# A change to a kernel

A Trainium2 kernel in raw Bass. Each change is traced through the code before it is run; then its result is given, and at the end why.

## The inputs

From the reference program:

~~~python
D_MODEL = 2048
BATCH = 1
SEQ = 256
DEPTH = 1
CHUNK = 64
QBLOCK = 128
EPS = 1e-6
MLA_HEADS = 8
MLA_NOPE = 128
MLA_ROPE = 64
MLA_V = 128
MLA_QK = MLA_NOPE + MLA_ROPE
Q_LORA = 512
KV_LORA = 256
ROPE_THETA = 10000.0
DSA_HEADS = 8
DSA_HD = 128
IDX_HEADS = 16
IDX_HD = 64
DSA_TOPK = 256
REL_BUCKETS = 32
REL_MAX_DIST = 128
PEER_HEADS = 8
PEER_NKEYS = 128
PEER_EXPERTS = PEER_NKEYS * PEER_NKEYS
PEER_DKEY = 256
PEER_TOPK = 16
MIX_WIDTH = MLA_HEADS * MLA_V + DSA_HEADS * DSA_HD
IN_SPLITS = (Q_LORA, KV_LORA, MLA_ROPE,
             DSA_HEADS * DSA_HD, DSA_HEADS * DSA_HD, DSA_HEADS * DSA_HD,
             IDX_HEADS * IDX_HD, IDX_HD, IDX_HEADS)
IN_WIDTH = sum(IN_SPLITS)
IN_OFFSETS = tuple(int(o) for o in np.cumsum(IN_SPLITS)[:-1])
kernel_name = "hybrid_mla_dsa_peer_block"
_drawn_inputs = setup_inputs
def setup_inputs(seed: int = 0) -> dict:
    key = jax.random.key(seed)
    ks = jax.random.split(key, 20)
    f32 = jnp.float32
    def nrm(k, shape, scale):
        return jax.random.normal(k, shape, f32) * scale
    def gain(k, shape):
        return 1.0 + 0.01 * jax.random.normal(k, shape, f32)
    return {
        "x": nrm(ks[0], (BATCH, SEQ, D_MODEL), 1.0),
        "g_attn": gain(ks[1], (DEPTH, D_MODEL)),
        "w_in": nrm(ks[2], (DEPTH, D_MODEL, IN_WIDTH), D_MODEL ** -0.5),
        "g_cq": gain(ks[3], (DEPTH, Q_LORA)),
        "g_ckv": gain(ks[4], (DEPTH, KV_LORA)),
        "w_uq": nrm(ks[5], (DEPTH, Q_LORA, MLA_HEADS * MLA_QK), Q_LORA ** -0.5),
        "w_ukv": nrm(ks[6], (DEPTH, KV_LORA, MLA_HEADS * (MLA_NOPE + MLA_V)), KV_LORA ** -0.5),
        "g_mla_q": gain(ks[7], (DEPTH, MLA_QK)),
        "g_mla_k": gain(ks[8], (DEPTH, MLA_QK)),
        "g_dsa_q": gain(ks[9], (DEPTH, DSA_HD)),
        "g_dsa_k": gain(ks[10], (DEPTH, DSA_HD)),
        "rel_bias": nrm(ks[11], (REL_BUCKETS, DSA_HEADS), 0.5),
        "w_o": nrm(ks[12], (DEPTH, MIX_WIDTH, D_MODEL), MIX_WIDTH ** -0.5),
        "g_ffn": gain(ks[13], (DEPTH, D_MODEL)),
        "w_pq": nrm(ks[14], (DEPTH, D_MODEL, PEER_HEADS * PEER_DKEY), D_MODEL ** -0.5),
        "sub_keys": nrm(ks[15], (DEPTH, PEER_HEADS, 2, PEER_NKEYS, PEER_DKEY // 2), (PEER_DKEY // 2) ** -0.5),
        "u_tab": nrm(ks[16], (DEPTH, PEER_EXPERTS, D_MODEL), D_MODEL ** -0.5),
        "v_tab": nrm(ks[17], (DEPTH, PEER_EXPERTS, D_MODEL), PEER_HEADS ** -0.5),
    }
def setup_inputs(seed=0):
    import zlib
    import numpy as np
    out = dict(_drawn_inputs(seed))
    spreads = {}
    factors = {'g_cq': 8.0,
     'g_ckv': 7.848,
     'g_mla_q': 8.0,
     'g_mla_k': 8.0,
     'g_dsa_q': 41.918,
     'g_dsa_k': 42.111,
     'g_ffn': 24.16,
     'rel_bias': 6.302}
    for name, (base, spread) in spreads.items():
        noise = np.random.default_rng([zlib.crc32(name.encode()), seed]).standard_normal(out[name].shape)
        drawn = base * np.exp(spread * noise) if base else spread * noise
        out[name] = __import__('jax').numpy.asarray(drawn.astype(out[name].dtype))
    for name, factor in factors.items():
        out[name] = (out[name] * factor).astype(out[name].dtype)
    return out
~~~

## The kernel

This version passes the check below. Parts that the changes do not touch are left out, as marked.

~~~python
import math
from contextlib import ExitStack
import concourse.bass as bass
import numpy as np
from concourse import mybir
def build_block(nc, io):
    F32 = mybir.dt.float32
    F32R = mybir.dt.float32r
    U32 = mybir.dt.uint32
    BF16 = mybir.dt.bfloat16
    ALU = mybir.AluOpType
    ACT = mybir.ActivationFunctionType
    AX = mybir.AxisListType.X
    ds = bass.ds
    P = 128
    SEQ, D = io["x"].shape
    TT = SEQ // P
    KD = D // P
    IN_W = io["w_in"].shape[1]
    QL, CKV, ROPE = 512, 256, 64
    NH, NOPE, HD = 8, 128, 128
# ... lines 22 to 24 left out
    TOPK, NKEY = 16, 128
# ... lines 26 to 28 left out
    O_QD = O_KR + ROPE
    O_KD = O_QD + NH * HD
# ... lines 31 to 34 left out
    assert O_WI + IH == IN_W
    UNIT = 1024
    SKEW = 16
# ... lines 38 to 40 left out
    LAST_W = IN_W - 512 * (N_IN - 1)
    U_IN, U_WO, U_PQ = 8 * N_IN, 8 * (D // 512), 2 * 16
    NX = 4
    XW = D // NX
    B_IN = 0
# ... lines 46 to 61 stand in the diff
        def sem(name):
            return ctx.enter_context(nc.semaphore(name))
        with ExitStack() as split_ctx:
            def split_sb(name, shape):
                return split_ctx.enter_context(nc.sbuf_tensor(name, shape, F32R))
            hT_hi = split_sb("hT_hi", [P, KD, SEQ])
            hT_lo = split_sb("hT_lo", [P, KD, SEQ])
            whi = [split_sb(f"w_hi{i}", [P, PIECE]) for i in range(NPART)]
            wlo = [split_sb(f"w_lo{i}", [P, PIECE]) for i in range(NPART)]
        late = sb("late", [P, 2 * KD * SEQ + 2 * NPART * PIECE])
        acts = sb("acts", [P, NKEY * SEQ])
        raw_all = sb("raw", [P, NRAW * UNIT])
        raw = [raw_all[:, UNIT * i:UNIT * i + UNIT] for i in range(NRAW)]
        ident = sb("ident", [P, P])
# ... lines 76 to 78 left out
        slotT = sb("slotT", [P, 3, N_DN])
# ... lines 80 to 83 left out
        ps = ctx.enter_context(nc.psum_tensor("ps", [P, 8, 512], F32))
# ... lines 85 to 92 left out
        rs_row = early[:, 1280:1280 + N_DN]
        krot = early[:, 0:512]
        gelu_buf = [early[:, 1024 + N_DN * i:1024 + N_DN * i + N_DN] for i in range(2)]
        def region(at, n):
            return acts[:, at:at + n]
# ... lines 98 to 117 left out
        assert A_TAIL + 1024 <= NKEY * SEQ
        rope_tmp = [proj[0][:, 256 * i:256 * i + 256] for i in range(3)] + [proj[1][:, 0:256], proj[1][:, 256:320]]
        relu_buf = [proj[i][:, 0:512] for i in range(2)]
        work = [region(A_WU + 9728 + 256 * b, 256) for b in range(TT)]
# ... lines 122 to 125 left out
        xs = [region(D * b, D) for b in range(TT)]
        xn = [region(TT * D + D * b, D) for b in range(TT)]
        A_X2 = A_WU
        x2 = [region(A_X2 + D * b, D) for b in range(TT)]
        x2n = [region(D * b, D) for b in range(TT)]
        A_QR = TT * D
# ... lines 132 to 138 stand in the diff
        assert A_ROW + D <= NKEY * SEQ
        hF = region(A_HF, KD * N_DN).rearrange("p (k t) -> p k t", k=KD)
        hs = [region(A_HS + D * i, D) for i in range(2)]
# ... lines 142 to 155 stand in the diff
        score = [region(A_SCORE + 2048 * b, 2048).rearrange("p (c n) -> p c n", c=16) for b in range(TT)]
        A_SLOT = A_TK
        slot = region(A_SLOT, 3 * SEQ).rearrange("p (f s) -> p f s", f=3)
        h_score = region(A_TK + 768, 256).rearrange("p (f n) -> p f n", f=2)
        cand = region(A_TK + 1024, 256)
        pick = early[:, 512:1024].rearrange("p (f k j) -> p f k j", f=2, k=TOPK)
        pair16 = lambda at: region(A_TK + 1280 + at, 32).rearrange("p (f j) -> p f j", f=2)
        top_v, top_iu, top_i, c_digit_u, c_digit = pair16(0), pair16(32).bitcast(U32), pair16(64), pair16(96).bitcast(U32), pair16(128)
        c_v, c_iu = region(A_TK + 1440, 16), region(A_TK + 1456, 16).bitcast(U32)
        gate_sum = region(A_TK + 1472, 32).rearrange("p (f j) -> p f j", f=2)
        hot_tables = [at.bitcast(BF16).rearrange("p (f t n) -> p f t n", f=4, t=4) for at in (early[:, 0:1024], region(A_TK, 1024))]
        hot0, hot1 = [at[:, 0:3] for at in hot_tables], [at[:, 3] for at in hot_tables]
        gate_part = [region(A_TK + 1024 + N_DN * i, N_DN) for i in range(2)] + [slotT[:, 2, :]]
# ... lines 169 to 178 stand in the diff
        ss_h = stat[:, 16:80].rearrange("p (b k h) -> p b k h", b=TT, k=4)
        rs_h = stat[:, 80:144].rearrange("p (b k h) -> p b k h", b=TT, k=4)
        j_max, j_nmax = stat[:, 144:176], stat[:, 176:208]
        j_sum, j_rec = stat[:, 208:240], stat[:, 240:272]
        top8 = stat[:, 272:280]
# ... lines 184 to 187 left out
        xT_in = [sem(f"xT_in{i}") for i in range(KD // 2)]
# ... lines 189 to 202 left out
        slotT_mm, slotT_done, ones_set, applied = sem("slotT_mm"), sem("slotT_done"), sem("ones_set"), sem("applied")
        gelu_done, hot_eq, hot_done, gate_mm, gated = sem("gelu_done"), sem("hot_eq"), sem("hot_done"), sem("gate_mm"), sem("gated")
        unit_in = [sem(f"unit_in{i}") for i in range(NRING)]
        row_in = [sem(f"row_in{i}") for i in range(NROW)]
        unit_used, row_used = sem("unit_used"), sem("row_used")
        hF_done, rs_mm, rs_row_done, hF_raw, gain_row_in, hs_ready, idx_ready = sem("hF_done"), sem("rs_mm"), sem("rs_row_done"), sem("hF_raw"), sem("gain_row_in"), sem("hs_ready"), sem("idx_ready")
        hs_in, idx_in, gsp_in, mask_set, acc_set, turn_kept = sem("hs_in"), sem("idx_in"), sem("gsp_in"), sem("mask_set"), sem("acc_set"), sem("turn_kept")
        lent_in, acc_sum, warm_set = sem("lent_in"), sem("acc_sum"), sem("warm_set")
        gsp_ready, a_done, w_ready, acc_in = sem("gsp_ready"), sem("a_done"), sem("w_ready"), sem("acc_in")
        pair_mm, outT_done, outT_mm = sem("pair_mm"), sem("outT_done"), sem("outT_mm")
        out_ready, out_sent = sem("out_ready"), sem("out_sent")
# ... lines 214 to 252 left out
        SELECT_AT = 38
# ... lines 254 to 270 left out
            return 4 + k % NT
        def norm_chunk(nth, k):
            return ps[:, norm_bank(k), 0:SEQ] if nth else xT[:, k, :]
        HEAD_ORDER = [(h + 6) % NH for h in range(NH)]
        N_AHEAD = 3
# ... lines 276 to 284 stand in the diff
        block = ctx.enter_context(nc.Block())
        def width(n):
            return LAST_W if isinstance(n, int) and n == N_IN - 1 else 512
        @block.sync
        def _(sp):
            def load(u, j, src):
                if not (isinstance(u, int) and u < NRAW):
                    sp.wait_ge(lo_done, u * 2 - 2 * (NRAW - 1))
                dst = raw[j % NRAW][:, 0:src.free_size()]
                if len(src.shape) == 3:
                    dst = dst.rearrange("p (k n) -> p k n", k=src.shape[1])
                sp.dma_start(dst, src).then_inc(raw_ready[j % NRAW], 16)
            win = io["w_in"].rearrange("(k p) n -> p k n", p=P)
            for n in range(8):
                k = slice(2 * n, 2 * n + 2)
                if n:
                    sp.dma_start(xT[:, k, :], io["xT"][:, k, :]).then_inc(xT_in[n], 16)
                load(n, n, win[:, k, 0:512])
            sp.dma_start(ident[:, :], io["ident"]).then_inc(const_in, 16)
            sp.dma_start(eps[:, :], io["eps"]).then_inc(const_in, 16)
# ... lines 305 to 325 left out
            for j in range(2):
                sp.wait_ge(lo_done, 2 * (B_U + 2 * j + 1) - 2 * (NRAW - 1))
                sp.dma_start(ring[j], u_unit(j)).then_inc(unit_in[j], 16)
            sp.wait_ge(piece_used, 2 * B_U)
            for j in range(2, NRING):
                sp.dma_start(ring[j], u_unit(j)).then_inc(unit_in[j], 16)
            with sp.Fori(1, NKEY // NRING) as i:
                for j in range(0, NRING, 2):
                    sp.wait_ge(unit_used, i * NRING + (j + 1 - NRING))
                    sp.dma_start(ring[j], u_unit(i * NRING + j)).then_inc(unit_in[j], 16)
            def v_units(i):
                for j in range(0, NRING, 2):
                    sp.wait_ge(unit_used, i * NRING + (NKEY + j + 1 - NRING))
                    sp.dma_start(ring[j], io["v_tab"][ds(i * (NRING * P) + j * P, P), :]).then_inc(unit_in[j], 16)
# ... lines 340 to 362 stand in the diff
        def _(pool):
            pool.dma_start(acts[0:32, A_BIAS:A_BIAS + 512], io["bucket_hot"]).then_inc(hot_in, 16)
            pool.dma_start(acts[0:32, A_BIAS + 512:A_BIAS + 520], io["rel_bias"]).then_inc(hot_in, 16)
            pool.wait_ge(piece_used, 1)
            pool.dma_start(iota[:, :], io["iota"]).then_inc(mask_in, 16)
            pool.dma_start(early[:, 1280:1408], io["rope_tab"]).then_inc(mask_in, 16)
            pool.dma_start(early[:, 512:1024], io["chunk_mask"]).then_inc(mask_in, 16)
            pool.dma_start(early[:, 1408:1536], io["rope_gain"].to_broadcast([P, 128])).then_inc(mask_in, 16)
            x_cols, x_rows = acts[:, 0:TT * D].rearrange("p (b d) -> p b d", b=TT), io["x"].rearrange("(b p) d -> p b d", p=P)
            for n in range(NX):
                pool.wait_ge(piece_used, 2 * n + 2)
                cols = slice(n * XW, n * XW + XW)
                pool.dma_start(x_cols[:, :, cols], x_rows[:, :, cols]).then_inc(x_in[n], 16)
            for i in range(6):
                pool.wait_ge(piece_used, 10 + 4 * i)
                dst, src, k = (w_uq, io["w_uq"], i) if i < 4 else (w_ukv, io["w_ukv"], i - 4)
                pool.dma_start(dst[:, k, :], src[k * P:k * P + P, :]).then_inc(wu_in, 16)
            pool.wait_ge(vec_ready, 1)
            pool.wait_ge(piece_used, 48)
            pool.dma_start(io["bias_scratch"], acts[0:8, A_VEC:A_VEC + 512].unsqueeze(1).to_broadcast([8, SKEW, 512])).then_inc(vec_out, 16)
            pool.wait_ge(vec_out, 16)
            for b in range(TT):
                for p in range(0, P, SKEW):
                    first = SEQ - 1 - b * P - p
                    src = bass.AP(io["bias_scratch"].tensor, first, [[511, SKEW], [512 * SKEW, NH], [1, SEQ]])
                    pool.dma_start(bias[b][p:p + SKEW], src).then_inc(bias_in, 16)
            pool.wait_ge(logit_mm, 8)
            pool.dma_start(acts[:, A_X2:A_X2 + TT * D].rearrange("p (b d) -> p b d", b=TT), io["x"].rearrange("(b p) d -> p b d", p=P)).then_inc(x_back, 16)
            pool.wait_ge(ylo_done, 8)
            pool.dma_start(subk, io["sub_keys"]).then_inc(subk_in, 16)
            pool.dma_start(row[0], io["g_row"].to_broadcast([P, D])).then_inc(gain_row_in, 16)
            pool.wait_ge(x2_done, 16)
            pool.dma_start(io["x2_scratch"].rearrange("(b p) d -> p b d", p=P), acts[:, A_X2:A_X2 + TT * D].rearrange("p (b d) -> p b d", b=TT)).then_inc(x2_stored, 16)
            pool.wait_ge(x2_stored, 16)
            def gather(n):
# ... lines 398 to 400 left out
                    pool.wait_ge(piece_used, 2 * B_U)
                table = io["u_rows"] if n < N_OWN else io["v_tab"]
                k = n % N_OWN
                if n >= NROW:
# ... lines 405 to 419 stand in the diff
            gathers(0, 1)
            pool.wait_ge(hs_ready, 2)
            for i in range(2):
                pool.dma_start(hs[i][helpers, :], hs[i][lenders[i], :]).then_inc(hs_in, 16)
            gathers(1, NROW)
            pool.wait_ge(score_done, 2 * NH)
            pool.memset(region(A_ONES, A_SCORE - A_ONES), 1.0).then_inc(ones_set, 1)
            gathers(NROW, NROW + 8)
            pool.wait_ge(slot_ready, NH)
            pool.memset(region(A_SCORE, 2048), 1.0).then_inc(ones_set, 1)
            gathers(NROW + 8, NROW + 24)
# ... lines 431 to 448 stand in the diff
            def link(*ins):
                for i in ins:
                    i.then_inc(act_chain, 1)
                links[0] += len(ins)
# ... lines 453 to 459 left out
            def norm_square(nth, xs, junk_to, b, n):
# ... lines 461 to 464 left out
                cols = slice(n * XW, n * XW + XW)
                nc.scalar.activation(junk_to[b][:, cols], xs[b][:, cols], ACT.Square, accum_out=ss_part[:, b, n:n + 1]).then_inc(x_sq, 1)
            def norm_root(nth):
                act.wait_ge(x_sum, nth + 1)
                nc.scalar.activation(rs_x, ss_x, ACT.Sqrt, bias=eps[:, :], scale=1.0 / D).then_inc(x_root, 1)
# ... lines 470 to 483 left out
            def side_out(x, dst, src, func=ACT.Copy, scale=1.0):
                act.wait_ge(side_mm, x + 1)
                nc.scalar.activation(dst, src, func, scale=scale).then_inc(side_done, 1)
            squares_so_far = [0]
            def sum_squares(b, kind, h):
                src = (qm_h[b][:, h, :], kv_h[b][:, h, 0:NOPE], proj[b][:, O_QD + h * HD:O_QD + h * HD + HD], proj[b][:, O_KD + h * HD:O_KD + h * HD + HD])[kind]
# ... lines 490 to 492 left out
                nc.scalar.activation(junk[:, 0:src.free_size()], src, ACT.Square, accum_out=ss_h[:, b, kind, h:h + 1]).then_inc(sq_done, 1)
            def exps(j):
                S = P * (JOBS[j][2] + 1)
                act.wait_ge(logit_done, j + 1)
                for hh in range(2):
                    part = logit[j % 2][:, hh * S:hh * S + S]
                    ins = nc.scalar.activation(part, part, ACT.Exp, bias=j_nmax[:, 2 * j + hh:2 * j + hh + 1],
                                               accum_out=j_sum[:, 2 * j + hh:2 * j + hh + 1])
                ins.then_inc(exp_done, 1)
            def probT_out(j):
                S = P * (JOBS[j][2] + 1)
# ... lines 504 to 513 left out
            act.dma_start(xT[:, 0:2, :], io["xT"][:, 0:2, :]).then_inc(xT_in[0], 16)
            act.dma_start(gains[:, :], io["gains"]).then_inc(gain_in, 16)
# ... lines 516 to 532 left out
            for s in range(SLOTS):
                split_hi(16 + s, s, width(W_IN_ORDER[s // 8 + 2]) if s < 8 * (N_IN - 2) else PIECE)
                if s in FIRST_AT:
                    for k in range(2 * FIRST_AT.index(s), 2 * FIRST_AT.index(s) + 2):
                        act.wait_ge(piece_used, 16 * (N_IN - 1) + k + 1)
                        nc.scalar.activation(hT_hi[:, k, :], y_first[:, k, :], ACT.Copy).then_inc(first_hi, 1)
# ... lines 539 to 573 left out
                for c in range(2 * (s - 1 - DOTS_AT), 2 * (s - 1 - DOTS_AT) + 2):
                    if 0 <= c < DOTS:
                        S = P * (c // (IH // 2) + 1)
# ... lines 577 to 615 left out
            def queries_out(c):
                act.wait_ge(piece_used, 2 * (B_PQ + PQ_UNITS.index((c, 1))) + 2)
                nc.scalar.activation(qr[:, c, :], ps[:, c % 2, 0:SEQ], ACT.Copy).then_inc(qr_done, 1)
# ... lines 619 to 636 left out
            def gelu(c):
                act.wait_ge(unit_used, c + 1)
                dst = acts_c[c]
                if c >= FIRST_G:
                    dst = gelu_buf[c % 2]
                    if c >= FIRST_G + 2:
                        act.wait_ge(applied, c - FIRST_G - 1)
                nc.scalar.activation(dst, ps[:, c % 4, 0:N_DN], ACT.Gelu).then_inc(gelu_done, 1)
# ... lines 645 to 655 left out
            scale_after = {group_chunk(g) - 1: g for g in range(N_GRP)}
            def odd_unit(c):
                act.wait_ge(unit_used, c + 1 - NRING)
                src = io["u_tab"] if c < NKEY else io["v_tab"]
                act.dma_start(ring[c % NRING], src[c % NKEY * P:c % NKEY * P + P, :]).then_inc(unit_in[c % NRING], 16)
            for c in range(NKEY):
                gelu(c)
                if c % 2:
                    odd_unit(c + NRING)
                if c == FIRST_G - 4:
                    act.wait_ge(slot_ready, TT * NH)
                    nc.scalar.activation(slot[:, 2, :], slot[:, 2, :], ACT.Exp).then_inc(cexp_done, 1)
                if c in scale_after:
                    hot_scale(scale_after[c])
                if c == WEIGH_AT - 2:
                    act.wait_ge(row_used, N_OWN)
                    nc.scalar.activation(a_sel, a_sel, ACT.Gelu).then_inc(a_done, 1)
            for c in range(NKEY + 1, 2 * NKEY - NRING, 2):
                odd_unit(c + NRING)
            for p in range(KD // 2):
                act.wait_ge(pair_mm, p + 1)
                nc.scalar.activation(outT[:, 2 * p:2 * p + 2, :], ps[:, pair_bank(p), 0:2 * N_DN].rearrange("p (k t) -> p k t", k=2),
                                     ACT.Copy).then_inc(outT_done, 1)
        @block.vector
        def _(dve):
# ... lines 681 to 695 left out
            def norm_sum(nth):
                dve.wait_ge(x_sq, 2 * NX * (nth + 1))
                V.tensor_reduce(ss_x, ss_part, AX, ALU.add).then_inc(x_sum, 1)
# ... lines 699 to 701 left out
            def norm_lo(nth, gain, k):
                dve.wait_ge(hThi_done, nth * KD + k + 1)
                V.scalar_tensor_tensor(hT_lo[:, k, :], norm_chunk(nth, k), gains[:, gain + k:gain + k + 1],
                                       hT_hi[:, k, :].bitcast(F32), ALU.mult, ALU.subtract).then_inc(hTlo_done, 1)
# ... lines 706 to 709 left out
            for u in range(16):
# ... lines 711 to 713 left out
                if u == 9:
                    dve.wait_ge(vec_mm, 1)
                    V.tensor_copy(acts[0:8, A_VEC:A_VEC + 512], ps[0:8, 7, :]).then_inc(vec_ready, 1)
# ... lines 717 to 740 left out
            def rotated_keys(b):
# ... lines 742 to 746 left out
                V.tensor_tensor(krot.rearrange("p (h d) -> p h d", h=NH), rot.unsqueeze(1).to_broadcast([P, NH, ROPE]), per_head(b, 1, ROPE), ALU.mult).then_inc(tok_ready, 1)
            def score_keys(c):
                b, pr = c // (IH // 2), c % (IH // 2)
                S = P * (b + 1)
                acc = work[b][:, 0:S]
# ... lines 752 to 770 left out
            def logits(j):
                g, pr, b = JOBS[j]
                S = P * (b + 1)
# ... lines 774 to 777 left out
                for hh in range(2):
                    h = 2 * pr + hh
                    add = bias[b][:, h, 0:S] if g else chunk_mask[:, b, 0:S]
# ... lines 781 to 783 left out
                V.tensor_reduce(j_nmax[:, 2 * j:2 * j + 2], logit[j % 2][:, 0:2 * S].rearrange("p (h s) -> p h s", h=2), AX, ALU.max, negate=True).then_inc(logit_done, 1)
            def normalise(j):
                S = P * (JOBS[j][2] + 1)
# ... lines 787 to 792 left out
            def y_lo(j):
# ... lines 794 to 796 left out
                V.tensor_tensor(hT_lo[:, k:k + 2, b * P:b * P + P], ps[:, 7, 0:256].rearrange("p (h t) -> p h t", h=2),
                                hT_hi[:, k:k + 2, b * P:b * P + P].bitcast(F32), ALU.subtract).then_inc(ylo_done, 1)
            def residual(i):
# ... lines 800 to 805 left out
                for b in range(TT):
                    cols = x2[b][:, n * 512:n * 512 + 512]
                    V.tensor_tensor(cols, ps[:, 2 * (i % 2) + b, :], cols, ALU.add).then_inc(x2_done, 1)
            for s in range(SLOTS):
                split_lo(16 + s, s, width(W_IN_ORDER[s // 8 + 2]) if s < 8 * (N_IN - 2) else PIECE)
                if s in FIRST_AT:
                    for k in range(2 * FIRST_AT.index(s), 2 * FIRST_AT.index(s) + 2):
                        dve.wait_ge(first_hi, k + 1)
                        V.tensor_tensor(hT_lo[:, k, :], y_first[:, k, :], hT_hi[:, k, :].bitcast(F32), ALU.subtract).then_inc(first_lo, 1)
                if s == 2:
                    dve.wait_ge(c_root, 2)
                    link(V.reciprocal(rs_c, rs_c))
                    for b in range(TT):
                        V.tensor_scalar(proj[b][:, O_CQ:O_CQ + QL], proj[b][:, O_CQ:O_CQ + QL], rs_c[:, b:b + 1], None, ALU.mult).then_inc(cn_done, 1)
                        V.tensor_scalar(proj[b][:, O_CKV:O_CKV + CKV], proj[b][:, O_CKV:O_CKV + CKV], rs_c[:, 2 + b:3 + b], None, ALU.mult).then_inc(cn_done, 1)
                if s == 4:
                    dve.wait_ge(mask_in, 64)
                for b in range(TT):
                    if s == ROOT_AT[b]:
                        dve.wait_ge(sq_done, 16 * (b + 1))
                        V.tensor_scalar(ss_h[:, b, 1, :], ss_h[:, b, 1, :], ss_kr[:, b:b + 1], None, ALU.add).then_inc(ss_done, 1)
                    if s == ROOT_AT[b] + 1:
# ... lines 828 to 831 left out
                        V.tensor_tensor(kn, kn, per_head(b, 1, NOPE), ALU.mult).then_inc(tok_ready, 1)
# ... lines 833 to 853 left out
                turn = s - SELECT_AT
# ... lines 855 to 860 left out
                if 0 <= turn - 4 * TT < TT:
                    b = turn - 4 * TT
                    S = P * (b + 1)
# ... lines 864 to 871 left out
                if s in (ROOT2_AT, ROOT2_AT + 1):
                    b = s - ROOT2_AT
                    kd = proj[b][:, O_KD:O_VD].rearrange("p (h d) -> p h d", h=NH)
                    V.tensor_tensor(kd, kd, per_head(b, 3, HD), ALU.mult).then_inc(tok_ready, 1)
# ... lines 876 to 901 left out
            norm_los(3)
            split_lo(B_PQ + 3, 3)
            norm_sum(1)
            norm_reciprocal(1)
            dve.wait_ge(rs_ready, 2)
# ... lines 907 to 921 stand in the diff
                V.tensor_tensor(hF[:, k:k + 4, :], hF[:, k:k + 4, :], rs_row.unsqueeze(1).to_broadcast([P, 4, N_DN]), ALU.mult).then_inc(hF_done, 1)
            steps = [0]
            def step(*ins):
                ins[-1].then_inc(head_step, 1)
                steps[0] += 1
                dve.wait_ge(head_step, steps[0])
            def top_k(b, hp, between=lambda: None):
                i, to = NH * b + hp, TOPK * (NH * b + HEAD_ORDER[hp])
                dve.wait_ge(score_done, TT * hp + b + 1)
                halves = [h_score[:, f, :] for f in range(2)]
                step(V.tensor_copy(h_score, region(A_SCORE + 256 * i, 256).rearrange("p (f n) -> p f n", f=2)))
# ... lines 933 to 959 left out
                step(V.tensor_tensor(pick, c_digit.unsqueeze(3).to_broadcast([P, 2, TOPK, TOPK]),
                                     iota[:, 0:TOPK].unsqueeze(1).unsqueeze(1).to_broadcast([P, 2, TOPK, TOPK]), ALU.is_equal))
                between()
                step(V.tensor_tensor(pick, pick, top_i.unsqueeze(2).to_broadcast([P, 2, TOPK, TOPK]), ALU.mult))
                between()
                for f in range(2):
                    V.tensor_reduce(slot[:, f, to:to + TOPK], pick[:, f], AX, ALU.add)
                V.tensor_scalar(slot[:, 2, to:to + TOPK], c_v, c_v[:, 0:1], None, ALU.subtract).then_inc(slot_ready, 1)
                dve.wait_ge(slot_ready, i + 1)
            rows_done = [0]
            def next_row(count=1):
                for n in range(rows_done[0], rows_done[0] + count):
# ... lines 972 to 979 stand in the diff
                        dve.wait_ge(row_used, n)
                        V.scalar_tensor_tensor(acc, row[n % NROW], w_sp[:, n - N_OWN:n - N_OWN + 1], acc, ALU.mult, ALU.add).then_inc(row_used, 1)
                    rows_done[0] += 1
            lo_halves = [2 * 8]
            def weights_low():
                if lo_halves[0] < 2 * U_PQ:
                    split_lo_half(B_PQ + lo_halves[0] // 2, lo_halves[0] // 2, lo_halves[0] % 2)
                    lo_halves[0] += 1
            def row_numbers(hp):
                h = HEAD_ORDER[hp]
                cols = slice(TOPK * h, TOPK * h + TOPK)
                V.scalar_tensor_tensor(idx[:, cols], slot[:, 0, cols], float(NKEY), slot[:, 1, cols], ALU.mult, ALU.add).then_inc(idx_ready, 1)
# ... lines 992 to 994 left out
                weights_low()
                weights_low()
            while lo_halves[0] < 2 * U_PQ:
                weights_low()
# ... lines 999 to 1005 stand in the diff
            for hp in range(N_AHEAD, NH):
                top_k(0, hp)
                row_numbers(hp)
                next_row(2)
            for hp in range(NH):
                top_k(1, hp)
                next_row(2)
            next_row(2)
            def hots(g):
                if g >= 2:
                    dve.wait_ge(gate_mm, g - 1)
                for f, dst in ((1, hot1[g % 2]), (0, hot0[g % 2][:, 2])):
                    ins = V.tensor_tensor(dst, iota[:, :].unsqueeze(1).to_broadcast([P, 4, P]),
                                          slotT[:, f, 4 * g:4 * g + 4].unsqueeze(2).to_broadcast([P, 4, P]), ALU.is_equal)
                ins.then_inc(hot_eq, 1)
            gates_made, applies_made = [0], [0]
            def gate(g):
                if g == 0:
                    dve.wait_ge(ones_set, 3)
                    dve.wait_ge(gelu_done, FIRST_G)
                dve.wait_ge(gate_mm, g + 1)
                if applies_made[0]:
                    dve.wait_ge(applied, applies_made[0])
                a = acts_e[:, :, 4 * g:4 * g + 4].rearrange("p e t -> p t e")
                V.tensor_tensor(a, a, ps[:, 4 + g % 2, :].rearrange("p (t e) -> p t e", t=4), ALU.mult).then_inc(gated, 1)
                gates_made[0] += 1
            def apply(c):
                dve.wait_ge(gelu_done, c + 1)
                if c == FIRST_G:
# ... lines 1035 to 1037 left out
                V.tensor_tensor(acts_c[c], acts_c[c], gelu_buf[c % 2], ALU.mult).then_inc(applied, 1)
                applies_made[0] += 1
            dve.wait_ge(cexp_done, 1)
            gates = slot[:, 2, :].rearrange("p (h j) -> p h j", j=TOPK)
            link(V.tensor_reduce(gate_sum[:, 0, :], gates, AX, ALU.add))
            link(V.reciprocal(gate_sum[:, 1, :], gate_sum[:, 0, :]))
            V.tensor_tensor(gates, gates, gate_sum[:, 1, :].unsqueeze(2).to_broadcast([P, TT * NH, TOPK]), ALU.mult).then_inc(slot_done, 1)
            dve.wait_ge(slot_done, 1)
# ... lines 1046 to 1053 stand in the diff
                link(V.tensor_copy(gate_bf, gate_part[2]))
# ... lines 1055 to 1070 stand in the diff
                        hots(g + 1)
                else:
# ... lines 1073 to 1084 stand in the diff
                    V.tensor_scalar(acc, acc, own_row, None, ALU.mult).then_inc(acc_set, 1)
                    dve.wait_ge(w_ready, 1)
                    dve.wait_ge(acc_set, 1)
                if c > WEIGH_AT and c % 2:
# ... lines 1089 to 1106 stand in the diff
                dve.wait_ge(outT_mm, p + 1)
                cols = slice(256 * p, 256 * p + 256)
                for part in range(2):
                    rows = x_rest[part].shape[0]
                    V.tensor_tensor(o_rest[part][:, cols], ps[0:rows, pair_bank(p), 256 * part:256 * part + 256], x_rest[part][:, cols], ALU.add).then_inc(out_ready, 1)
        @block.tensor
        def _(pe):
            mm = nc.tensor.matmul
            def norm_transpose(k):
                if k >= NT:
                    pe.wait_ge(hTlo_done, KD + k + 1 - NT)
                for b in range(TT):
                    ins = nc.tensor.transpose(ps[:, norm_bank(k), b * P:b * P + P], x2[b][:, k * P:k * P + P], ident[:, :])
# ... lines 1120 to 1142 left out
            def up_projection(g):
# ... lines 1144 to 1149 left out
                src, w, ks = (cqT, w_uq[:, :, n * 512:n * 512 + 512], 4) if n < 3 else (ckvT, w_ukv[:, :, (n - 3) * 512:(n - 3) * 512 + 512], 2)
# ... lines 1151 to 1153 left out
            def indexer_dots(c):
                b, pr = c // (IH // 2), c % (IH // 2)
                S = P * (b + 1)
# ... lines 1157 to 1162 left out
            def products(j):
                g, pr, b = JOBS[j]
                S = P * (b + 1)
# ... lines 1166 to 1209 left out
            mm(ps[0:8, 7, :], acts[0:32, A_BIAS + 512:A_BIAS + 520], acts[0:32, A_BIAS:A_BIAS + 512], start=True, stop=True).then_inc(vec_mm, 1)
# ... lines 1211 to 1299 left out
            for pair in range(NH):
                for r in range(4):
                    if pair and r < 2:
                        pe.wait_ge(qr_done, 2 * pair + r - 1)
                    for half in range(2):
                        if not pair:
                            pe.wait_ge(hTlo_done, KD + 8 * (r // 2) + 4 * half + 4)
# ... lines 1307 to 1316 left out
            def u_chunk(i, q):
                if not (isinstance(i, int) and i == 0):
                    pe.wait_ge(gelu_done, i * 4 + (q - 3))
                elif q == 2:
                    pe.wait_ge(score_done, 2 * NH)
                pe.wait_ge(unit_in[q], i * 16 + 16)
                for k in range(KD):
                    ins = mm(ps[:, q, 0:N_DN], ring[q][:, k * P:k * P + P], hF[:, k, :], start=k == 0, stop=k == KD - 1)
                ins.then_inc(unit_used, 1)
# ... lines 1326 to 1331 left out
            def gate_group(g, par, first):
                if not first:
                    pe.wait_ge(gated, g - 1)
                pe.wait_ge(hot_done, g * 12 + 12)
                for k in range(4):
                    for part in range(3):
                        ins = mm(ps[:, 4 + par, k * P:k * P + P], hot1[par][:, k, :], hot0[par][:, part, k, :], start=part == 0, stop=part == 2)
                ins.then_inc(gate_mm, 1)
            FG = FIRST_G // 4
            for q in range(4):
                u_chunk(0, q)
            with pe.Fori(1, FG) as i:
                for q in range(4):
                    u_chunk(i, q)
# ... lines 1346 to 1358 stand in the diff
                for part, t0, rows in ((0, N_DN - P, P), (1, 0, N_DN - P)):
                    for k in range(2):
                        at = 256 * part + P * k
                        ins = nc.tensor.transpose(ps[0:rows, pair_bank(p), at:at + P], outT[:, 2 * p + k, t0:t0 + rows], ident[:, :])
                ins.then_inc(outT_mm, 1)
            def v_chunk(i, q, first=False, last=False):
                pe.wait_ge(unit_in[q], i * 16 + (16 * NKEY // NRING + 16))
                for k in range(KD):
                    if first and k == 8:
                        pe.wait_ge(gelu_done, NKEY)
                    at = N_DN * (k % 2)
                    ins = mm(ps[:, pair_bank(k // 2), at:at + N_DN], ring[q][:, k * P:k * P + P], acts[:, ds(i * (4 * N_DN) + q * N_DN, N_DN)],
# ... lines 1371 to 1375 left out
                if not last:
                    ins.then_inc(unit_used, 1)
            v_chunk(0, 0, first=True)
            pe.wait_ge(applied, NKEY - FIRST_G)
# ... lines 1380 to 1394 left out
def shape_constants(seq):
# ... lines 1396 to 1404 left out
    made = {
        "ident": np.eye(128), "iota": np.tile(np.arange(128), (128, 1)), "eps": np.full((128, 1), 1e-6),
# ... lines 1407 to 1409 left out
def kernel(**inputs):
# ... lines 1411 to 1431 left out
    io = {n[3:]: nc.dram_tensor(n, v.shape, _mybir.dt.from_np(v.dtype), kind="ExternalInput").ap() for n, v in arrays.items()}
    io["out"] = nc.dram_tensor("out_0", (seq, d), f32, kind="ExternalOutput").ap()
    io["x2_scratch"] = nc.dram_tensor("x2_scratch", (seq, d), f32, kind="Internal").ap()
    io["bias_scratch"] = nc.dram_tensor("bias_scratch", (8, 16, 512), f32, kind="Internal").ap()
# ... lines 1436 to 1438 left out
~~~

## The check

Each version is built for the chip and then run in the instruction-level simulator with its race detector on. The run must end, and the outputs must be finite and agree with the reference within bounds. A version can fail by a data race, a semaphore race, a deadlock, NaN or inf, wrong values, a read of memory that it has not written, or a refusal by the build. The simulator fills memory that was never written with NaN and refuses most reads of bytes that still belong to an earlier tile.

## Change 1, to the kernel above

~~~diff
--- before.py
+++ after.py
@@ -46,16 +46,15 @@
     B_WO = B_IN + U_IN
     B_PQ = B_WO + U_WO
     B_U = B_PQ + U_PQ
-    SHARE = 4
-    N_SP = P - P // SHARE
+    N_SP, N_HELP, N_SLOT, N_TURN = 100, 25, 4, 24
     N_DN = SEQ - N_SP
     NRING, NROW = 4, 5
     N_PICK = NH * TOPK
-    N_OWN = N_PICK * N_SP // P
-    N_TURN = N_PICK - N_OWN
+    N_OWN = N_PICK - N_TURN
+    N_LENT = N_SLOT * N_TURN
     N_GRP = N_DN // 4
-    FIRST_G = NKEY - 2 * N_GRP
-    assert N_OWN == (SHARE - 1) * N_TURN and N_DN % 4 == 0 and FIRST_G % 4 == 0
+    FIRST_G = NKEY - 2 * N_GRP - 2
+    assert N_SP == N_SLOT * N_HELP and N_SP + N_HELP <= P and N_LENT <= N_OWN and N_DN % 4 == 0 and FIRST_G % 4 == 0
     with ExitStack() as ctx:
         def sb(name, shape, dt=F32):
             return ctx.enter_context(nc.sbuf_tensor(name, shape, dt))
@@ -132,7 +131,7 @@
         qr = region(A_QR, 16 * SEQ).rearrange("p (c t) -> p c t", c=16)
         A_SUBK = A_X2 + TT * D
         subk = region(A_SUBK, 16 * NKEY).rearrange("p (c n) -> p c n", c=16)
-        A_HF = NKEY * N_DN
+        A_HF = max(NKEY * N_DN, A_SUBK + 16 * NKEY + TT * 2048)
         A_HS = A_HF + KD * N_DN
         A_ACC = A_HS + 2 * D
         A_ROW = A_ACC + D
@@ -142,14 +141,15 @@
         acc = region(A_ACC, D)
         acc_copy = region(A_HF, D)
         lent = hs[1]
-        lenders, helpers = [slice(i, P, SHARE) for i in range(SHARE - 1)], slice(SHARE - 1, P, SHARE)
+        lenders, helpers = [slice(N_HELP * i, N_HELP * i + N_HELP) for i in range(N_SLOT)], slice(N_SP, N_SP + N_HELP)
+        owners, others = slice(0, N_SP), slice(N_SP, P)
         row = [region(A_ROW, D)] + [late[:, (2 + i) * D:(3 + i) * D] for i in range(4)]
         ring = [raw_all[:, 2 * UNIT * i:2 * UNIT * i + 2 * UNIT] for i in range(2)] + [late[:, 2 * UNIT * i:2 * UNIT * i + 2 * UNIT] for i in range(2)]
         idx = sel[:, 0:N_PICK].bitcast(U32)
         w_sp = sel[:, N_PICK:2 * N_PICK]
         a_sel = sel[:, 2 * N_PICK:2 * N_PICK + N_OWN]
         own_row, help_count = sel[:, 2 * N_PICK + N_OWN:2 * N_PICK + N_OWN + 1], sel[:, 2 * N_PICK + N_OWN + 1:2 * N_PICK + N_OWN + 2]
-        A_SCORE = NKEY * N_DN - TT * 2048
+        A_SCORE = A_HF - TT * 2048
         A_TK = A_ROW + D
         assert A_TK + 1504 <= NKEY * SEQ
         A_ONES = FIRST_G * N_DN
@@ -169,10 +169,11 @@
         gate_bf = region(A_TK + 1344, N_DN // 2).bitcast(BF16)
         acts_c = [region(N_DN * c, N_DN) for c in range(NKEY)]
         acts_e = region(0, NKEY * N_DN).rearrange("p (e t) -> p e t", t=N_DN)
+        X_CHUNKS = -(-2 * D // N_DN)
+        A_OUT = X_CHUNKS * N_DN
         x_rest = [acts[0:P, 0:D], acts[0:N_DN - P, D:2 * D]]
-        o_rest = [acts[0:P, 26 * N_DN:26 * N_DN + D], acts[0:N_DN - P, 26 * N_DN + D:26 * N_DN + 2 * D]]
-        outT = region(52 * N_DN, KD * N_DN).rearrange("p (k t) -> p k t", k=KD)
-        assert 2 * D <= 26 * N_DN
+        o_rest = [acts[0:P, A_OUT:A_OUT + D], acts[0:N_DN - P, A_OUT + D:A_OUT + 2 * D]]
+        outT = region(2 * A_OUT, KD * N_DN).rearrange("p (k t) -> p k t", k=KD)
         ss_x, rs_x = stat[:, 0:2], stat[:, 2:4]
         ss_c, rs_c = stat[:, 4:8], stat[:, 8:12]
         ss_kr = stat[:, 12:14]
@@ -276,9 +277,9 @@
         WEIGH_AT = NKEY - 6
         PACE_FROM, PACE_TO = NKEY - 11, 2 * NKEY - 6
         def group_chunk(g):
-            if g < 2:
-                return FIRST_G + 2 + g
-            return FIRST_G + 2 * g
+            if g == 0:
+                return FIRST_G + 3
+            return FIRST_G + 2 + 2 * g
         PQ_UNITS = [(2 * (u // 4) + u % 2, u // 2 % 2) for u in range(U_PQ)]
         def pair_bank(p):
             return (p + 4) % 8
@@ -340,23 +341,22 @@
             with sp.Fori(0, 8) as i:
                 v_units(i)
             sp.wait_ge(x2_stored, 16)
-            sp.wait_ge(unit_used, NKEY + 26)
+            sp.wait_ge(unit_used, NKEY + X_CHUNKS)
             for n in range(8):
                 v_units(8 + n)
                 cols = slice(512 * (n // 2), 512 * (n // 2) + 512)
-                rows = helpers if n % 2 else slice(P, SEQ)
+                rows = others if n % 2 else slice(P, SEQ)
                 sp.dma_start(x_rest[n % 2][:, cols], io["x2_scratch"][rows, cols]).then_inc(x2_back, 16)
             with sp.Fori(16, NKEY // NRING) as i:
                 v_units(i)
             sp.wait_ge(acc_sum, 1)
-            for rows in lenders:
-                sp.dma_start(io["out"][rows, :], acc[rows, :]).then_inc(out_sent, 16)
+            sp.dma_start(io["out"][owners, :], acc[owners, :]).then_inc(out_sent, 16)
             for n in range(4):
                 sp.wait_ge(out_ready, 4 * n + 4)
                 cols = slice(n * 512, n * 512 + 512)
                 sp.dma_start(io["out"][P:SEQ, cols], o_rest[0][:, cols]).then_inc(out_sent, 16)
-                sp.dma_start(io["out"][helpers, cols], o_rest[1][:, cols]).then_inc(out_sent, 16)
-            sp.wait_ge(out_sent, 16 * (8 + SHARE - 1))
+                sp.dma_start(io["out"][others, cols], o_rest[1][:, cols]).then_inc(out_sent, 16)
+            sp.wait_ge(out_sent, 16 * 9)
             sp.wait_ge(x2_stored, 16)
             sp.wait_ge(vec_out, 16)
         @block.gpsimd
@@ -405,15 +405,17 @@
                     pool.wait_ge(row_used, n + 1 - NROW)
                 if n >= N_OWN:
                     pool.wait_ge(unit_used, PACE_FROM + (n - N_OWN) * (PACE_TO - PACE_FROM) // N_OWN)
-                pool.indirect_dma_start(row[n % NROW], None, table, bass.IndirectOffsetOnAxis(ap=idx[:, k:k + 1], axis=0)).then_inc(row_in[n % NROW], 16)
+                parts = slice(0, N_SP + N_HELP if k < N_LENT else N_SP)
+                pool.indirect_dma_start(row[n % NROW][parts, :], None, table, bass.IndirectOffsetOnAxis(ap=idx[parts, k:k + 1], axis=0)).then_inc(row_in[n % NROW], 16)
             def lend_picks(h):
                 pool.wait_ge(idx_ready, N_AHEAD + h)
-                at = N_OWN + TOPK * (h % 2)
-                pool.dma_start(idx[helpers, TOPK * h:TOPK * h + TOPK], idx[lenders[h // 2], at:at + TOPK]).then_inc(idx_in, 16)
-                pool.wait_ge(idx_in, 16 * (h + 1))
+                for at in range(TOPK * h, TOPK * h + TOPK, 8):
+                    rows, src = lenders[at // N_TURN], N_OWN + at % N_TURN
+                    pool.dma_start(idx[helpers, at:at + 8], idx[rows, src:src + 8]).then_inc(idx_in, 16)
+                pool.wait_ge(idx_in, 32 * (h + 1))
             def gathers(first, end):
                 for n in range(first, end):
-                    if n < N_OWN and n % TOPK == 0:
+                    if n < N_LENT and n % TOPK == 0:
                         lend_picks(n // TOPK)
                     gather(n)
             pool.dma_start(acc, io["x2_scratch"][0:P, :]).then_inc(acc_in, 16)
@@ -431,18 +433,20 @@
             pool.wait_ge(slot_ready, 2 * NH)
             pool.memset(region(A_SCORE + 2048, 2048), 1.0).then_inc(ones_set, 1)
             gathers(NROW + 24, N_TURN + 2 * NROW)
+            pool.wait_ge(row_used, N_TURN)
+            pool.dma_start(hs[0][helpers, :], hs[0][lenders[2], :]).then_inc(hs_in, 16)
+            gathers(N_TURN + 2 * NROW, N_TURN + 3 * NROW)
             pool.wait_ge(gsp_ready, 1)
             for i, rows in enumerate(lenders):
                 pool.dma_start(w_sp[helpers, N_TURN * i:N_TURN * i + N_TURN], w_sp[rows, N_OWN:N_PICK]).then_inc(gsp_in, 16)
-            pool.wait_ge(row_used, N_TURN)
-            pool.dma_start(hs[0][helpers, :], hs[0][lenders[2], :]).then_inc(hs_in, 16)
-            gathers(N_TURN + 2 * NROW, N_OWN + N_TURN + 2 * NROW)
-            for i in range(2):
+            gathers(N_TURN + 3 * NROW, 2 * N_TURN + 2 * NROW)
+            pool.wait_ge(row_used, 2 * N_TURN)
+            pool.dma_start(hs[1][helpers, :], hs[1][lenders[3], :]).then_inc(hs_in, 16)
+            gathers(2 * N_TURN + 2 * NROW, N_OWN + N_TURN + 2 * NROW)
+            for i in range(N_SLOT):
                 pool.wait_ge(turn_kept, i + 1)
                 pool.dma_start(lent[lenders[i], :], acc_copy[helpers, :]).then_inc(lent_in, 16)
-                gathers(N_OWN + (i + 1) * N_TURN + 2 * NROW, min(N_OWN + (i + 2) * N_TURN + 2 * NROW, 2 * N_OWN))
-            pool.wait_ge(row_used, 2 * N_OWN)
-            pool.dma_start(lent[lenders[2], :], acc[helpers, :]).then_inc(lent_in, 16)
+                gathers(min(N_OWN + (i + 1) * N_TURN + 2 * NROW, 2 * N_OWN), min(N_OWN + (i + 2) * N_TURN + 2 * NROW, 2 * N_OWN))
         @block.scalar
         def _(act):
             links = [0]
@@ -907,15 +911,11 @@
             V.memset(ones, 1.0)
             for b in range(TT):
                 V.tensor_scalar(diag[b], ident[:, :], rs_x[:, b:b + 1], None, ALU.mult).then_inc(diag_done, 1)
-            n0 = P // SHARE
             for k in range(0, KD, 4):
-                V.tensor_tensor(hF[:, k:k + 4, 0:n0], hT_hi[:, k:k + 4, helpers].bitcast(F32), hT_lo[:, k:k + 4, helpers].bitcast(F32), ALU.add)
-                V.tensor_tensor(hF[:, k:k + 4, n0:N_DN], hT_hi[:, k:k + 4, P:SEQ].bitcast(F32), hT_lo[:, k:k + 4, P:SEQ].bitcast(F32),
-                                ALU.add).then_inc(hF_raw, 1)
+                V.tensor_tensor(hF[:, k:k + 4, :], hT_hi[:, k:k + 4, N_SP:SEQ].bitcast(F32), hT_lo[:, k:k + 4, N_SP:SEQ].bitcast(F32), ALU.add).then_inc(hF_raw, 1)
                 split_lo(B_PQ + 4 + k // 4, k // 4)
             dve.wait_ge(rs_mm, 1)
-            V.tensor_copy(rs_row[:, 0:n0], ps[:, 6, helpers])
-            V.tensor_copy(rs_row[:, n0:N_DN], ps[:, 6, P:SEQ]).then_inc(rs_row_done, 1)
+            V.tensor_copy(rs_row, ps[:, 6, N_SP:SEQ]).then_inc(rs_row_done, 1)
             dve.wait_ge(rs_row_done, 1)
             dve.wait_ge(hF_raw, 4)
             for k in range(0, KD, 4):
@@ -972,8 +972,8 @@
                     dve.wait_ge(row_in[n % NROW], 16 * (n // NROW + 1))
                     if n < N_OWN:
                         turn = n // N_TURN
-                        if n % N_TURN == 0:
-                            dve.wait_ge(hs_in, 32 if turn < 2 else 48)
+                        if n % N_TURN == 0 and turn < N_SLOT:
+                            dve.wait_ge(hs_in, 16 * max(2, turn + 1))
                         V.scalar_tensor_tensor(row[n % NROW], row[n % NROW], 1.0, hs[turn % 2], ALU.mult, ALU.mult,
                                                accum_out=a_sel[:, n:n + 1]).then_inc(row_used, 1)
                     else:
@@ -999,7 +999,7 @@
             dve.wait_ge(gain_row_in, 16)
             for i in range(2):
                 V.scalar_tensor_tensor(hs[i], x2[0], rs_x[:, 0:1], row[0], ALU.mult, ALU.mult).then_inc(hs_ready, 1)
-            V.tensor_reduce(help_count, ident[:, helpers], AX, ALU.add).then_inc(mask_set, 1)
+            V.tensor_reduce(help_count, ident[:, others], AX, ALU.add).then_inc(mask_set, 1)
             dve.wait_ge(mask_set, 1)
             V.tensor_scalar(own_row, help_count, -1.0, 1.0, ALU.mult, ALU.add).then_inc(mask_set, 1)
             dve.wait_ge(hs_ready, 2)
@@ -1046,8 +1046,8 @@
             V.tensor_copy(w_sp, slot[:, 2, 0:N_PICK]).then_inc(gsp_ready, 1)
             next_row(2)
             dve.wait_ge(slotT_mm, TT)
-            n0 = P // SHARE
-            V.tensor_copy(slotT[:, :, 0:n0], ps[:, 6, 0:384].rearrange("p (f t) -> p f t", f=3)[:, :, helpers]).then_inc(slotT_done, 1)
+            n0 = P - N_SP
+            V.tensor_copy(slotT[:, :, 0:n0], ps[:, 6, 0:384].rearrange("p (f t) -> p f t", f=3)[:, :, others]).then_inc(slotT_done, 1)
             V.tensor_copy(slotT[:, :, n0:N_DN], ps[:, 7, 0:384].rearrange("p (f t) -> p f t", f=3)).then_inc(slotT_done, 1)
             dve.wait_ge(slotT_done, TT)
             for part in range(2):
@@ -1055,16 +1055,14 @@
                 link(V.tensor_copy(gate_part[part], gate_bf))
                 link(V.tensor_tensor(gate_part[2], gate_part[2], gate_part[part], ALU.subtract))
             hots(0)
-            hots(1)
             apply(FIRST_G)
             apply(FIRST_G + 1)
             next_row()
-            gate(0)
-            hots(2)
+            hots(1)
             apply(FIRST_G + 2)
             next_row()
-            gate(1)
-            g = 2
+            gate(0)
+            g = 1
             for c in range(FIRST_G + 4, NKEY):
                 if c % 2 == 0:
                     if g + 1 < N_GRP:
@@ -1073,12 +1071,12 @@
                     gate(g)
                     g += 1
                 apply(c - 1)
-                if rows_done[0] < N_OWN and c % 16 != 15:
-                    next_row()
+                if rows_done[0] < N_OWN:
+                    next_row(2 if c % 16 == 0 else 1)
                 if c == WEIGH_AT:
                     assert rows_done[0] == N_OWN
                     dve.wait_ge(a_done, 1)
-                    dve.wait_ge(gsp_in, 48)
+                    dve.wait_ge(gsp_in, 16 * N_SLOT)
                     V.tensor_tensor(w_sp[:, 0:N_OWN], a_sel, w_sp[:, 0:N_OWN], ALU.mult).then_inc(w_ready, 1)
                     dve.wait_ge(acc_in, 16)
                     dve.wait_ge(mask_set, 2)
@@ -1089,18 +1087,19 @@
                     next_row()
             assert g == N_GRP
             apply(NKEY - 1)
-            for turn in range(3):
+            dve.wait_ge(unit_used, NKEY)
+            for turn in range(N_SLOT):
                 next_row(N_OWN + (turn + 1) * N_TURN - rows_done[0])
-                if turn < 2:
-                    dve.wait_ge(unit_used, NKEY)
-                    dve.wait_ge(row_used, N_OWN + (turn + 1) * N_TURN)
-                    if turn:
-                        dve.wait_ge(lent_in, 16 * turn)
-                    V.tensor_copy(acc_copy, acc).then_inc(turn_kept, 1)
-                    dve.wait_ge(turn_kept, turn + 1)
-                    V.tensor_scalar(acc, acc, own_row, None, ALU.mult).then_inc(acc_set, 1)
-                    dve.wait_ge(acc_set, turn + 2)
-            dve.wait_ge(lent_in, 48)
+                dve.wait_ge(row_used, N_OWN + (turn + 1) * N_TURN)
+                if turn:
+                    dve.wait_ge(lent_in, 16 * turn)
+                V.tensor_copy(acc_copy, acc).then_inc(turn_kept, 1)
+                dve.wait_ge(turn_kept, turn + 1)
+                V.tensor_scalar(acc, acc, own_row, None, ALU.mult).then_inc(acc_set, 1)
+                dve.wait_ge(acc_set, turn + 2)
+            next_row(2 * N_OWN - rows_done[0])
+            dve.wait_ge(row_used, 2 * N_OWN)
+            dve.wait_ge(lent_in, 16 * N_SLOT)
             V.tensor_tensor(acc, acc, lent, ALU.add).then_inc(acc_sum, 1)
             dve.wait_ge(x2_back, 128)
             for p in range(KD // 2):
@@ -1346,13 +1345,16 @@
             slot_transposes()
             for q in range(4):
                 u_chunk(FG, q)
-                if q >= 2:
-                    gate_group(q - 2, q - 2, True)
-            with pe.Fori(FG + 1, NKEY // 4) as i:
+            gate_group(0, 0, True)
+            for q in range(4):
+                u_chunk(FG + 1, q)
+                if q % 2 == 0:
+                    gate_group(1 + q // 2, 1 - q // 2, q == 0)
+            with pe.Fori(FG + 2, NKEY // 4) as i:
                 for q in range(4):
                     u_chunk(i, q)
                     if q % 2 == 0:
-                        gate_group(i * 2 + (q // 2 - 2 * FG), q // 2, False)
+                        gate_group(i * 2 + (q // 2 - 2 * FG - 1), 1 - q // 2, False)
             pe.wait_ge(gated, N_GRP)
             def out_transposes(p):
                 pe.wait_ge(outT_done, p + 1)
~~~

### Trace

1. Hunks in order.
 - Constants: N_SP 96→100, N_HELP=25, N_SLOT=4, N_TURN=24, N_DN=156, N_OWN=104, N_LENT=96, N_GRP=39, FIRST_G=128-78-2=48.
 - A_HF becomes a max; A_SCORE is A_HF-4096.
 - lenders and helpers become contiguous partition ranges; owners (0..99) and others (100..127) are new.
 - o_rest and outT move: X_CHUNKS=27, A_OUT=4212.
 - group_chunk: g=0 at 51, else 50+2g.
 - sync: x_rest loads and output stores; out_sent total 9*16.
 - gpsimd: gathers limited to `parts`; lend_picks in 8-column pieces; two later hs loads; four lent copies.
 - vector: contiguous hF, rs_row and slotT copies; hs_in waits; gate schedule; four turns.
 - tensor: gate_group starts one chunk later.

2. Constants. 100==4*25, 125<=128, 96<=104, 156%4=0 and 48%4=0, so the assert holds. A_WU is left out, so A_HF cannot be formed. The max keeps A_SCORE at or above A_SUBK+2048, so the scores stay off subk. hF has 16*156=2496 columns, enough for acc_copy's 2048. gate_part ends at 1024+312=1336, below gate_bf at 1344.

3. Lent indices. For h=0, at=0 and 8 take lenders[0], columns 104 and 112. For h=1, at=16 takes lenders[0] column 120, and at=24 takes lenders[1] column 104. For h=5, at=88 takes lenders[3] column 120. Columns 104..127 belong to heads 6 and 7, which HEAD_ORDER puts first, and `pool.wait_ge(idx_ready, N_AHEAD + h)` asks for 3 at h=0. idx_in is awaited at 32(h+1), which is two DMAs per head. The indices are sound.

4. hs loads. Turns 0 and 1 wait for 32, turn 2 for 48, turn 3 for 64; rows 96..103 use hs[0] without a wait. The load of lenders[2] into hs[0] follows row_used 24, and that of lenders[3] into hs[1] follows row_used 48. Is a slot overwritten while it is read? No: turn 0 is finished at 24 and turn 1 at 48. Pool's gathers up to 57 need row_used 53, which the loaded rows permit.

5. Gate schedule. Vector does hots(0), apply 48 and 49, hots(1), apply 50, gate(0); then hots(2) at c=52, gate(1) at 53, and gate(38) at 127, giving g=39. Tensor does group 0 after chunk 51, group 1 after 52, group 2 after 54; Fori i=14 gives 3 and 4, i=31 gives 37 and 38, with parity 1 then 0, equal to g%2. hot_scale(1) follows gelu(51) and hot_scale(38) follows gelu(125). At c=53, gate(1) needs chunk 52, which needs gelu_done 49, and hot_scale(1), which needs hots(1): all issued earlier. At the end gate(38) needs chunk 126 and hot_scale(38); gelu(125) needs applied 76, reached by apply(123). No cycle appears.

6. Row count at WEIGH_AT. The printed calls before the loop give 10+16+2+2+2=32. From c=52 one row each, plus an extra at 64, 80, 96 and 112, reaches 104 at c=119: 32+68+4. The assert at 122 holds, and the scalar wait for 104 at c=120 can be met.

7. Turns. Vector keeps acc at rows 128, 152, 176 and 200. Gathers run to 137 before turn_kept 1; gather 137 needs row_used 133, and vector goes past 128 without any lent wait. Later gathers end at 161, 185 and 207, needing 157, 181 and 203, each behind a lent copy already issued. The last wait is 64, four copies. acc_copy is rewritten only after `dve.wait_ge(lent_in, 16 * turn)`. hF is free after `dve.wait_ge(unit_used, NKEY)`.

8. x_rest takes 4096 columns, below 27*156=4212, and its loads wait for unit_used 155; the last v_units before that wait, i=7 j=2, already waits for 28+127=155, so this adds no stall. Eight loads give x2_back 128; one plus eight stores give out_sent 144. Transposes take outT columns 28..155 for the second token block and 0..27 for the others. These agree with hF's N_SP:SEQ order.

9. Gather extent. `parts = slice(0, N_SP + N_HELP if k < N_LENT else N_SP)` writes partitions 0..124, or 0..99 for k=96..103. The consumer is unchanged: `V.scalar_tensor_tensor(row[n % NROW], row[n % NROW], 1.0, hs[turn % 2], ...)` covers all 128. Who writes partitions 125..127 of each row buffer?
 - row[0]: the `g_row` broadcast over P writes them under the name acts.
 - row[1]..row[4]: late columns 4096..12287. No printed line writes partitions 125..127 there under that name before the first read.
 The space comes from the closed split_ctx: hT_hi fills the first 4096 columns and hT_lo the next 4096, followed by the weight pieces. The old gather covered all partitions, so the first read of each row found late's own data. Now n=1 reads bytes on partitions 125..127 that still hold hT_lo's data. The unseen part of gather (lines 398 to 400) is not guessed at; no printed line shows a fill.

10. Is that read harmless in value? The result is written back in place, and partitions 125..127 are never refreshed. row[0] is multiplied by hs at n=0, 5, ..., 100, which is 21 times. g_ffn is scaled by 24.16, so an element with normalised size 3 has hs near 72, and 24*72^21 is near 10^40, above the fp32 limit. So inf arises on those partitions, and its signed sum into a_sel can be NaN. The final store takes `acc[owners, :]`, partitions 0..99, and the lent copies take 100..124, so neither reaches the output. It is a second fault, on the way only.

11. Correction to the scope of step 9: partitions 100..124 for k=96..103 also miss a refresh, but those bytes were written under the buffer's own name by earlier gathers, so they are stale but owned. Their terms enter `acc` on helper lanes only after the fourth turn was kept, and are unused.

12. Weighing. Schedules, counts and output indices close. The first fault met is the vector read at n=1 of row[1], partitions 125..127, on every schedule: late's bytes there still belong to hT_lo. The inf on the same lanes comes many rows later. The forecast is a refused read of another tile's data, with inf as the alternative if that read were let through.

Verdict before the run: it reads memory that it has not written, or goes out of bounds (chance of passing: 10 in 100).

### Result

The version read memory that it had not written, or went out of bounds.

~~~text
RuntimeError: Attempt to read data for sbuf tensor late (id: 16) accessed memory that's potentially conflicting with
  - hT_lo (line 65, 
~~~

## Trying a fix

Step 9 found it: `late` is read on partitions 125..127 while `hT_lo` owns them; the message is cut after "line 65,". All u gathers need P partitions, which also cures step 10's overflow. Separately, a Pool wait for 48 is put ahead of the fourth `hs_in` load.

~~~diff
--- before.py
+++ after.py
@@ -406,5 +406,5 @@
                 if n >= N_OWN:
                     pool.wait_ge(unit_used, PACE_FROM + (n - N_OWN) * (PACE_TO - PACE_FROM) // N_OWN)
-                parts = slice(0, N_SP + N_HELP if k < N_LENT else N_SP)
+                parts = slice(0, P if n < N_OWN else N_SP + N_HELP if k < N_LENT else N_SP)
                 pool.indirect_dma_start(row[n % NROW][parts, :], None, table, bass.IndirectOffsetOnAxis(ap=idx[parts, k:k + 1], axis=0)).then_inc(row_in[n % NROW], 16)
             def lend_picks(h):
@@ -442,4 +442,5 @@
             gathers(N_TURN + 3 * NROW, 2 * N_TURN + 2 * NROW)
             pool.wait_ge(row_used, 2 * N_TURN)
+            pool.wait_ge(hs_in, 48)
             pool.dma_start(hs[1][helpers, :], hs[1][lenders[3], :]).then_inc(hs_in, 16)
             gathers(2 * N_TURN + 2 * NROW, N_OWN + N_TURN + 2 * NROW)
~~~

Every u row is written on 128 partitions before Vector multiplies it; `idx` holds real picks on 125..127. The narrower v gathers leave only finite u products on lanes that are never stored. Pool's wait for 48 counts loads it has already issued, so it adds no cycle. Semaphore counts and space stay unchanged. The main risk is a fault in left-out lines or the new gate schedule, hidden until now. Chance of passing: 77 in 100.

The patched version passed the check.

The run confirms that the patched version passes; it was not run on a chip. The patch cures the read and gives up the narrowing for u gathers. "All u gathers need P partitions" is too strong for ownership: full gathers at n=1 to 4 would write each `late` row. The later ones serve the overflow of step 10. The try's sentence on the v gathers holds for partitions 125..127 only: for `k` from 96 to 103, partitions 100..124 keep earlier v rows, whose terms enter `acc` after the fourth copy was kept. `pool.wait_ge(hs_in, 48)` orders the fourth increment after the three that Vector's wait for 48 counts; that increment already followed Vector's wait, through gather 57's wait for `row_used` 53.

## Why change 1 failed

A tensor placed over freed space owns only the bytes that have been written under its own name. The rule comes from the stated check, which refuses most reads of bytes that still belong to an earlier tile. Before the change, the full-partition gather filled every lane of a row buffer ahead of its first product.

To this read only the checker objects. The Trainium skill's VectorE page says lanes have no cross-lane path, and of `acc` the printed code stores only `acc[owners, :]` and lends only lanes 100..124 (chip: not run).

The trace in hindsight. The forecast was right, by the right cause. The message names `late` and `hT_lo`; the partitions and the row follow from the printed code. Step 9 decided it, by setting the shortened gather against the unchanged consumer. The result settles the ownership question and that lines 398 to 400 hold no saving fill. Step 4 checked that no `hs` slot is overwritten too early, but not whether the fourth increment could be taken for the third. It could not: the load of `lenders[3]` follows gather 57's wait for `row_used` 53, which Vector reaches only past its wait for 48. Step 2 could not form `A_HF` because `A_WU` is left out. Step 10's overflow assumes an element size and that `g_row` carries `g_ffn`; no run showed it. In the patched version each u gather refreshes those lanes, so the repeated product does not arise.

To carry over. When a change narrows the partitions that a DMA writes into a buffer laid over freed tensors, check that every later read of that buffer touches only bytes already written under the new name.
